# A change to a kernel

A Trainium2 kernel in Tile. Each change is traced through the code before it is run; then its result is given, and at the end why.

## The inputs

From the reference program:

~~~python
D_MODEL = 1024
BATCH = 1
SEQ = 256
DEPTH = 2
N_MIXERS = 2
CONV_WIDTH = 3
N_HEADS = 8
HEAD_DIM = 64
V_DIM = 2 * HEAD_DIM
ROPE_THETA = 500000.0
ROT_DIM = HEAD_DIM // 4
Q_BLOCK = 128
D_FF = 2816
N_EXPERTS = 8
TOP_K = 2
D_FF_EXPERT = 3584
RMS_EPS = 1e-6
N_CONV_LAYERS = (DEPTH + 1) // 2
N_ATTN_LAYERS = DEPTH // 2
kernel_name = 'hybrid_shortconv_diffattn_moe_encoder'
_drawn_inputs = setup_inputs
def setup_inputs(seed: int = 0) -> dict:
    key = jax.random.key(seed)
    ks = iter(jax.random.split(key, 32))
    D = D_MODEL
    QKV = 2 * N_HEADS * HEAD_DIM * 2 + N_HEADS * V_DIM
    def nrm(shape, scale):
        return jax.random.normal(next(ks), shape, jnp.float32) * scale
    def gain(shape):
        return 1.0 + 0.05 * jax.random.normal(next(ks), shape, jnp.float32)
    return {
        'x': jax.random.normal(next(ks), (BATCH, SEQ, D), jnp.float32),
        'positions': jnp.broadcast_to(jnp.arange(SEQ, dtype=jnp.int32), (BATCH, SEQ)),
        'norm_mix': gain((DEPTH, D)),
        'norm_ffn': gain((DEPTH, D)),
        'conv_in': nrm((N_CONV_LAYERS, D, 3 * D), D ** -0.5),
        'conv_w': nrm((N_CONV_LAYERS, CONV_WIDTH, D), CONV_WIDTH ** -0.5),
        'conv_out': nrm((N_CONV_LAYERS, D, D), D ** -0.5),
        'attn_in': nrm((N_ATTN_LAYERS, D, QKV), D ** -0.5),
        'q_norm': gain((N_ATTN_LAYERS, HEAD_DIM)),
        'k_norm': gain((N_ATTN_LAYERS, HEAD_DIM)),
        'lam_q1': nrm((N_ATTN_LAYERS, HEAD_DIM), 0.1),
        'lam_k1': nrm((N_ATTN_LAYERS, HEAD_DIM), 0.1),
        'lam_q2': nrm((N_ATTN_LAYERS, HEAD_DIM), 0.1),
        'lam_k2': nrm((N_ATTN_LAYERS, HEAD_DIM), 0.1),
        'subln': gain((N_ATTN_LAYERS, V_DIM)),
        'attn_out': nrm((N_ATTN_LAYERS, N_HEADS * V_DIM, D), (N_HEADS * V_DIM) ** -0.5),
        'ffn_w1': nrm((N_CONV_LAYERS, D, D_FF), D ** -0.5),
        'ffn_w3': nrm((N_CONV_LAYERS, D, D_FF), D ** -0.5),
        'ffn_w2': nrm((N_CONV_LAYERS, D_FF, D), D_FF ** -0.5),
        'router': nrm((N_ATTN_LAYERS, D, N_EXPERTS), D ** -0.5),
        'moe_w1': nrm((N_ATTN_LAYERS, N_EXPERTS, D, D_FF_EXPERT), D ** -0.5),
        'moe_w3': nrm((N_ATTN_LAYERS, N_EXPERTS, D, D_FF_EXPERT), D ** -0.5),
        'moe_w2': nrm((N_ATTN_LAYERS, N_EXPERTS, D_FF_EXPERT, D), D_FF_EXPERT ** -0.5),
    }
def setup_inputs(seed=0):
    import zlib
    import numpy as np
    out = dict(_drawn_inputs(seed))
    spreads = {}
    factors = {'lam_q1': 3.224, 'lam_k1': 8.0, 'lam_q2': 2.744, 'lam_k2': 5.128}
    for name, (base, spread) in spreads.items():
        noise = np.random.default_rng([zlib.crc32(name.encode()), seed]).standard_normal(out[name].shape)
        drawn = base * np.exp(spread * noise) if base else spread * noise
        out[name] = jnp.asarray(drawn.astype(out[name].dtype))
    for name, factor in factors.items():
        out[name] = (out[name] * factor).astype(out[name].dtype)
    return out
~~~

## The kernel

This version passes the check below.

~~~python
import math
from contextlib import ExitStack
import numpy as np
import concourse.bass as bass
import concourse.tile as tile
from concourse import mybir
from concourse.bass import ds
from concourse._compat import with_exitstack
F32 = mybir.dt.float32
F32R = mybir.dt.float32r
I32 = mybir.dt.int32
BF16 = mybir.dt.bfloat16
AF = mybir.ActivationFunctionType
OP = mybir.AluOpType
AX = mybir.AxisListType
ET = mybir.EngineType
PSUM = bass.MemoryType.PSUM
P = 128
D = 1024
KD = D // P
NT = 256
NB = NT // P
DFF = 2816
KF = DFF // P
NE = 8
DFE = 3584
KE = DFE // P
NH = 8
HD = 64
ROT = 16
THETA = 500000.0
EPS = 1e-6
LAMBDA_INIT = 0.8 - 0.6 * math.exp(-0.3 * 1)
UNIT = 2048
HALF = UNIT // 2
RAW = 8
SPL = 3
GB = 4
HB = 1
def _round12(v):
    m, e = math.frexp(v)
    return math.ldexp(round(m * 4096.0), e - 12)
def _turn_parts(n):
    from fractions import Fraction
    pi = Fraction(3141592653589793238462643383279502884197169399375105820974944592307816406286,
                  10 ** 75)
    c = 1 / (2 * pi)
    out = []
    for _ in range(n):
        v = _round12(float(c))
        out.append(v)
        c -= Fraction(v)
    return out
@with_exitstack
def kernel_body(ctx: ExitStack, tc: tile.TileContext, x_in, positions, norm_mix, norm_ffn, conv_in,
                       conv_w, conv_out, attn_in, q_norm, k_norm, lam_q1, lam_k1, lam_q2, lam_k2, subln,
                       attn_out, ffn_w1, ffn_w3, ffn_w2, router, moe_w1, moe_w3, moe_w2, out):
    nc = tc.nc
    V, S, T = nc.vector, nc.scalar, nc.tensor
    const = ctx.enter_context(tc.tile_pool(name="const", bufs=1))
    small = ctx.enter_context(tc.tile_pool(name="small", bufs=2))
    rawp = ctx.enter_context(tc.tile_pool(name="raw", bufs=RAW))
    splp = ctx.enter_context(tc.tile_pool(name="spl", bufs=2 * SPL))
    work = ctx.enter_context(tc.tile_pool(name="work", bufs=2))
    psum = ctx.enter_context(tc.tile_pool(name="psum", bufs=4, space=PSUM))
    def mm_bank(name="mm"):
        return psum.tile([P, 512], F32, name=name, tag="mm", bufs=4)
    def yd_bank(name="yd"):
        return psum.tile([P, 512], F32, name=name, tag="yd", bufs=2)
    def tp_bank(name="tp"):
        return psum.tile([P, 512], F32, name=name, tag="tp", bufs=2)
    def tok(b):
        return slice(b * P, (b + 1) * P)
    def bcast(ap, off, n):
        return bass.AP(tensor=ap.tensor, offset=ap.offset + off, ap=[[0, P], [1, n]])
    def split(hi, lo, src):
        S.activation(hi, src, AF.Copy)
        V.tensor_tensor(lo, src, hi.bitcast(F32), op=OP.subtract)
    class Stream:
        def __init__(self, units):
            self.units = units
            self.raw = {}
            self.spl = {}
            self.nd = 0
            self.ns = 0
            self.done = 0
        def dma_to(self, j):
            while self.nd <= min(j, len(self.units) - 1):
                src, nk, nf = self.units[self.nd]
                r = rawp.tile([P, UNIT], F32, name="raw", tag="raw")
                nc.sync.dma_start(r[:, :nk * nf].rearrange("p (k f) -> p k f", k=nk), src)
                self.raw[self.nd] = r
                self.nd += 1
        def split_to(self, j):
            while self.ns <= min(j, len(self.units) - 1):
                i = self.ns
                self.dma_to(i)
                _, nk, nf = self.units[i]
                n = nk * nf // 2
                r = self.raw.pop(i)
                parts = []
                for h in range(2):
                    hi = splp.tile([P, HALF], F32R, name="whi", tag="whi")
                    lo = splp.tile([P, HALF], F32R, name="wlo", tag="wlo")
                    split(hi[:, :n], lo[:, :n], r[:, h * n:(h + 1) * n])
                    parts.append([t[:, :n].rearrange("p (k f) -> p k f", k=nk // 2) for t in (hi, lo)])
                self.spl[i] = parts
                self.ns += 1
                self.dma_to(i + RAW)
        def get(self, i):
            self.split_to(i)
            return self.spl[i]
        def release(self, ahead=SPL):
            self.spl.pop(self.done)
            self.done += 1
            self.split_to(self.done - 1 + ahead)
    def cols(w, c0, cw, k0, nk):
        return (w[k0 * P:(k0 + nk) * P, c0:c0 + cw].rearrange("(k p) f -> p k f", p=P), nk, cw)
    def down_units(w, k0, k1):
        return [cols(w, 0, D, k, 2) for k in range(k0, k1, 2)]
    ci, co = conv_in[0], conv_out[0]
    f1, f3, f2 = ffn_w1[0], ffn_w3[0], ffn_w2[0]
    ai, ao = attn_in[0], attn_out[0]
    units = []
    for j in range(4):
        for part in (1, 2, 0):
            units.append(cols(ci, part * D + j * 256, 256, 0, KD))
    units += down_units(co, 0, KD)
    FCH = [(c0, min(512, DFF - c0)) for c0 in range(0, DFF, 512)]
    FPARTS = [(0, 3), (3, len(FCH))]
    for n0, n1 in FPARTS:
        for c0, cw in FCH[n0:n1]:
            nk = min(KD, UNIT // cw)
            for w in (f1, f3):
                for k0 in range(0, KD, nk):
                    units.append(cols(w, c0, cw, k0, nk))
        units += down_units(f2, 4 * n0, min(4 * n1, KF))
    for c0 in (0, 1024, 2048, 512, 1536, 2560):
        for k0 in (0, 4):
            units.append(cols(ai, c0, 512, k0, 4))
    units += down_units(ao, 0, KD)
    ECH = DFE // 512
    def expert_units(w1, w3, w2):
        us = []
        for n in range(ECH):
            for w in (w1, w3):
                for k0 in (0, 4):
                    us.append(cols(w, n * 512, 512, k0, 4))
            if n >= 1:
                us += down_units(w2, 4 * n - 4, 4 * n)
        return us + down_units(w2, KE - 4, KE)
    for e in range(NE):
        units += expert_units(moe_w1[0, e], moe_w3[0, e], moe_w2[0, e])
    st = Stream(units)
    x = const.tile([P, NB, D], F32)
    xf = x_in.rearrange("o (b p) d -> (o b) p d", p=P)
    outf = out.rearrange("o (b p) d -> (o b) p d", p=P)
    gains = {}
    def load_gain(key, ap, row):
        g = work.tile([P, D], F32, name="gain", tag="gain", bufs=1)
        nc.gpsimd.dma_start(g, bcast(ap, row * D, D))
        gains[key] = g
    phases = ctx.enter_context(ExitStack())
    hp = phases.enter_context(tc.tile_pool(name="hp", bufs=1))
    ph1 = ctx.enter_context(ExitStack())
    p1 = ph1.enter_context(tc.tile_pool(name="p1", bufs=1))
    jp = p1.tile([P, P], I32)
    nc.gpsimd.iota(jp, pattern=[[1, P]], base=0, channel_multiplier=-1)
    ident = const.tile([P, P], F32)
    V.tensor_scalar(ident, jp, 0.0, None, op0=OP.is_equal)
    nc.sync.dma_start(x[:, 0, :], xf[0])
    nc.sync.dma_start(x[:, 1, :], xf[1])
    load_gain("conv", norm_mix, 0)
    st.dma_to(0)
    rows = p1.tile([24, P], F32)
    nc.sync.dma_start(rows, conv_w.rearrange("o l (k p) -> (o l k) p", p=P))
    posi = p1.tile([P, NB], I32)
    nc.sync.dma_start(posi, positions.rearrange("o (b p) -> p (o b)", p=P))
    rows2 = p1.tile([3 + KD, P], F32)
    for c in range(2):
        nc.sync.dma_start(rows2[0:1, c * HD:(c + 1) * HD], q_norm)
        nc.sync.dma_start(rows2[1:2, c * HD:(c + 1) * HD], k_norm)
    nc.sync.dma_start(rows2[2:3, :], subln)
    nc.sync.dma_start(rows2[3:3 + KD, :], norm_ffn[1:2].rearrange("l (k p) -> (l k) p", p=P))
    grot = p1.tile([P, 2, ROT], F32)
    lams = p1.tile([P, 4, HD], F32)
    nc.sync.dma_start(grot[:, 0, :], bcast(q_norm, 0, ROT))
    nc.sync.dma_start(grot[:, 1, :], bcast(k_norm, 0, ROT))
    for i, a in enumerate((lam_q1, lam_k1, lam_q2, lam_k2)):
        nc.sync.dma_start(lams[:, i, :], bcast(a, 0, HD))
    rsb = p1.tile([P, KD, NE], F32)
    nc.sync.dma_start(rsb, router[0].rearrange("(k p) e -> p k e", p=P))
    st.dma_to(RAW - 1)
    warm = const.tile([P, 1], F32)
    V.memset(warm, 0.0)
    S.activation(warm, warm, AF.Silu)
    slot1 = const.tile([P, P], F32)
    nc.gpsimd.iota(slot1, pattern=[[1, P]], base=1, channel_multiplier=0, allow_small_or_imprecise_dtypes=True)
    jme = p1.tile([P, NE, NE], F32)
    nc.gpsimd.iota(jme, pattern=[[-1, NE], [1, NE]], base=0, channel_multiplier=0,
                   allow_small_or_imprecise_dtypes=True)
    lower = const.tile([P, NE, NE], F32)
    tri = const.tile([P, P], BF16)
    ones = const.tile([P, P], BF16)
    def rsqrt(m, n):
        def t_(name, dt=F32):
            return small.tile([P, n], dt, name=name, tag=f"{name}{n}")
        yi = t_("ry", I32)
        V.tensor_scalar(yi, m.bitcast(I32), -0.5, float(0x5f3759df), op0=OP.mult, op1=OP.add)
        y = yi.bitcast(F32)
        def times(out, a, c, y):
            if n == 1:
                V.scalar_tensor_tensor(out, a, c, y, op0=OP.mult if c is m else OP.add, op1=OP.mult)
            elif c is m:
                V.tensor_tensor(out, a, m, op=OP.mult)
                V.tensor_tensor(out, out, y, op=OP.mult)
            else:
                V.scalar_tensor_tensor(out, a, c, y, op0=OP.add, op1=OP.mult)
        r, p, q, y1 = t_("rt"), t_("rp"), t_("rq"), t_("rz")
        times(r, y, m, y)
        V.tensor_scalar(p, r, 0.375, -1.25, op0=OP.mult, op1=OP.add)
        V.tensor_tensor(q, p, r, op=OP.mult)
        times(y1, q, 1.875, y)
        r, p, y2 = t_("rt"), t_("rp"), t_("rz")
        times(r, y1, m, y1)
        V.tensor_scalar(p, r, -0.5, 1.5, op0=OP.mult, op1=OP.add)
        V.tensor_tensor(y2, p, y1, op=OP.mult)
        return y2
    ys = {}
    def squares(b, i, y, ss):
        c = slice(i * 512, (i + 1) * 512)
        S.activation(y[:, c], x[:, b, c], AF.Square, scale=D ** -0.5, accum_out=ss[:, i:i + 1])
    def norm_begin():
        return work.tile([P, D], F32, name="y", tag="y"), small.tile([P, 2], F32, name="ss", tag="ss")
    def norm_end(b, key, y, ss):
        m = small.tile([P, 1], F32, name="ms", tag="ms")
        V.tensor_scalar(m, ss[:, 0:1], ss[:, 1:2], EPS, op0=OP.add, op1=OP.add)
        rstd = rsqrt(m, 1)
        for i in range(2):
            c = slice(i * 512, (i + 1) * 512)
            V.scalar_tensor_tensor(y[:, c], x[:, b, c], rstd, gains[key][:, c], op0=OP.mult, op1=OP.mult)
        ys[b] = y
        return rstd
    def norm_pre(b, key):
        y, ss = norm_begin()
        for i in range(2):
            squares(b, i, y, ss)
        return norm_end(b, key, y, ss)
    def transpose4(src, c0=0):
        tp = tp_bank()
        for c in range(4):
            T.transpose(tp[:, c * P:(c + 1) * P], src[:, (c0 + c) * P:(c0 + c + 1) * P], ident)
        return tp.rearrange("p (c t) -> p c t", c=4)
    def norm_T(b, hh, hl):
        for q in range(2):
            c = slice(4 * q, 4 * q + 4)
            split(hh[:, c, tok(b)], hl[:, c, tok(b)], transpose4(ys[b], 4 * q))
    def proj(outs, xt, w, tsl, first, last, c0=0, cw=None):
        cw = cw or w[0][0].shape[2] // len(outs)
        nk = w[0][0].shape[1]
        for h, (hi, lo) in enumerate(w):
            for kk in range(nk):
                xh, xl, c = xt(h * nk + kk)
                a, l = xh[:, c, tsl], xl[:, c, tsl]
                for i, o in enumerate(outs):
                    T.matmul(o, lhsT=a, rhs=hi[:, kk, c0 + i * cw:c0 + (i + 1) * cw], start=first and h + kk == 0, stop=False)
                for i, o in enumerate(outs):
                    T.matmul(o, lhsT=a, rhs=lo[:, kk, c0 + i * cw:c0 + (i + 1) * cw], start=False, stop=False)
                for i, o in enumerate(outs):
                    T.matmul(o, lhsT=l, rhs=hi[:, kk, c0 + i * cw:c0 + (i + 1) * cw], start=False,
                             stop=last and h == 1 and kk == nk - 1)
    def whole(xh, xl, k0=0):
        return lambda k: (xh, xl, k0 + k)
    def chunked(tiles, k0):
        return lambda k: (*tiles[(k0 + k) // 4], (k0 + k) % 4)
    def order(n, lead_in, lead_out):
        lead_out = min(lead_out, n - lead_in)
        seq = []
        for i0, i1, step in ((0, lead_in, lead_in), (lead_in, n - lead_out, 1), (n - lead_out, n, lead_out)):
            for i in range(i0, i1, max(step, 1)):
                for b in range(NB):
                    seq += [(b, j) for j in range(i, i + step)]
        return seq
    def add_x(b, banks, halves=(0, 1)):
        for i in halves:
            bank = banks[i]
            V.tensor_tensor(x[:, b, i * 512:(i + 1) * 512], bank, x[:, b, i * 512:(i + 1) * 512], op=OP.add)
    class Down:
        def __init__(self, u0, nu, xt):
            self.u0, self.nu, self.xt = u0, nu, xt
            self.banks = {}
        def step(self, b, i):
            if i == 0:
                f = yd_bank if b == 0 else mm_bank
                self.banks[b] = [f("yd0"), f("yd1")]
            proj(self.banks[b], self.xt(2 * i), st.get(self.u0 + i), tok(b), i == 0, i == self.nu - 1)
            if i == self.nu - 1:
                add_x(b, self.banks[b])
            if b == NB - 1:
                st.release()
        def last(self, b, n, then=lambda half: None):
            for half in range(2):
                for i in range(self.nu - n, self.nu):
                    proj([self.banks[b][half]], self.xt(2 * i), st.get(self.u0 + i), tok(b), i == 0,
                         i == self.nu - 1, half * 512, 512)
                    if half == 1 and b == NB - 1 and i < self.nu - 1:
                        st.release()
                add_x(b, self.banks[b], (half,))
                then(half)
            if b == NB - 1:
                st.release()
    def hpair():
        return (hp.tile([P, KD, NT], F32R, name="hh", tag="hh"), hp.tile([P, KD, NT], F32R, name="hl", tag="hl"))
    later = prepare_attention(dict(nc=nc, V=V, S=S, T=T, const=const, p1=p1, posi=posi, grot=grot, lams=lams, rows2=rows2,
                                   ident=ident, tp_bank=tp_bank, rsb=rsb, jme=jme, lower=lower, jp=jp, tri=tri,
                                   ones=ones), got := {})
    def spare(n):
        for _ in range(n):
            next(later, None)
    with ph1:
        hh, hl = hpair()
        for b in range(NB):
            norm_pre(b, "conv")
        for b in range(NB):
            norm_T(b, hh, hl)
        st.split_to(SPL - 1)
        load_gain("ffn", norm_ffn, 0)
        tpc = tp_bank()
        T.transpose(tpc[:, 0:24], rows, ident[:24, :24])
        cw_col = const.tile([P, 24], F32)
        V.tensor_copy(cw_col, tpc[:, 0:24])
        def gtile():
            return (p1.tile([P, 4, NT], F32R, name="gh", tag="gh", bufs=GB),
                    p1.tile([P, 4, NT], F32R, name="gl", tag="gl", bufs=GB))
        def cproj(u):
            parts = st.get(u)
            bank = mm_bank()
            for m in range(2):
                o = bank[:, m * NT:(m + 1) * NT]
                for k in range(KD):
                    hi, lo = parts[k // 4]
                    w = hi[:, k % 4, m * P:(m + 1) * P]
                    T.matmul(o, lhsT=w, rhs=hh[:, k, :], start=k == 0, stop=False)
                    T.matmul(o, lhsT=w, rhs=hl[:, k, :], start=False, stop=False)
                    T.matmul(o, lhsT=lo[:, k % 4, m * P:(m + 1) * P], rhs=hh[:, k, :], start=False,
                             stop=k == KD - 1)
            st.release()
            return bank
        zt = {}
        for j in range(4):
            pc = cproj(3 * j)
            csb = work.tile([P, 512], F32, name="csb", tag="w0")
            S.activation(csb, pc, AF.Copy)
            spare(2)
            pv = cproj(3 * j + 1)
            u = p1.tile([P, 2, NT + 2], F32, name="u", tag="u")
            V.memset(u[:, :, 0:1], 0.0)
            V.memset(u[:, :, NT + 1:NT + 2], 0.0)
            V.tensor_tensor(u[:, :, 1:NT + 1], pv.rearrange("p (m t) -> p m t", m=2),
                            csb.rearrange("p (m t) -> p m t", m=2), op=OP.mult)
            cv = work.tile([P, 2, NT], F32, name="cv", tag="w1")
            for m in range(2):
                wc = [cw_col[:, jj * 8 + 2 * j + m:jj * 8 + 2 * j + m + 1] for jj in range(3)]
                V.tensor_scalar(cv[:, m, :], u[:, m, 0:NT], wc[0], None, op0=OP.mult)
                for jj in (1, 2):
                    V.scalar_tensor_tensor(cv[:, m, :], u[:, m, jj:jj + NT], wc[jj], cv[:, m, :],
                                           op0=OP.mult, op1=OP.add)
            spare(2)
            pb = cproj(3 * j + 2)
            z = work.tile([P, 2, NT], F32, name="z", tag="w0")
            V.tensor_tensor(z, pb.rearrange("p (m t) -> p m t", m=2), cv, op=OP.mult)
            if j % 2 == 0:
                zt[j // 2] = gtile()
            c = slice(2 * (j % 2), 2 * (j % 2) + 2)
            split(zt[j // 2][0][:, c, :], zt[j // 2][1][:, c, :], z)
            spare(2)
        u0 = 12
        def finish(dn, seq, key, nxt, hh, hl):
            for n, (b, i) in enumerate(seq):
                if b < HB and i >= dn.nu - 3:
                    if i == dn.nu - 1:
                        dn.last(b, 3)
                else:
                    dn.step(b, i)
                if i == dn.nu - 1:
                    norm_pre(b, key)
                    if b == 0:
                        norm_T(0, hh, hl)
                    else:
                        load_gain(*nxt)
        hh, hl = hpair()
        finish(Down(u0, 4, lambda k0: chunked(zt, k0)), order(4, 1, 3), "ffn", ("attn", norm_mix, 1), hh, hl)
        u0 += 4
        for part, (n0, n1) in enumerate(FPARTS):
            seq = []
            for n in range(n0, n1):
                nk = min(KD, UNIT // FCH[n][1])
                seq += [(n, which, k0, nk) for which in (1, 3) for k0 in range(0, KD, nk)]
            hb, s1b, gt = {}, {}, {}
            def ffn_unit(b, i):
                n, which, k0, nk = seq[i]
                cw = FCH[n][1]
                if k0 == 0:
                    hb[b] = mm_bank(f"h{which}")
                o = hb[b][:, :cw]
                proj([o], whole(hh, hl, k0), st.get(u0 + i), tok(b), k0 == 0, k0 + nk == KD)
                if b == NB - 1:
                    st.release()
                if k0 + nk < KD:
                    return
                if which == 1:
                    s1b[b] = work.tile([P, 512], F32, name="s1", tag="w0")
                    S.activation(s1b[b][:, :cw], o, AF.Silu)
                    return
                g = work.tile([P, 512], F32, name="g", tag="w1")
                V.tensor_tensor(g[:, :cw], o, s1b[b][:, :cw], op=OP.mult)
                m = cw // P
                tp = tp_bank()
                for c in range(m):
                    T.transpose(tp[:, c * P:(c + 1) * P], g[:, c * P:(c + 1) * P], ident)
                if n not in gt:
                    gt[n] = gtile()
                split(gt[n][0][:, :m, tok(b)], gt[n][1][:, :m, tok(b)],
                      tp[:, :cw].rearrange("p (c t) -> p c t", c=m))
            for j, (b, i) in enumerate(order(len(seq), SPL if part == 0 else 0, 0)):
                if part == 0 and j == 2:
                    norm_T(1, hh, hl)
                ffn_unit(b, i)
                spare(1)
            u0 += len(seq)
            k0, k1 = 4 * n0, min(4 * n1, KF)
            nu = (k1 - k0) // 2
            dn = Down(u0, nu, lambda k, k0=k0, gt=gt: chunked(gt, k0 + k))
            if part == 0:
                for b, i in order(nu, 0, 0):
                    dn.step(b, i)
                    spare(2)
            else:
                hh, hl = hpair()
                finish(dn, order(nu, 0, SPL), "attn", ("moe", norm_ffn, 1), hh, hl)
            u0 += nu
        spare(1000)
    rope_q, rope_k, gcol2, neglam, gsub, rg = got["all"]
    with ExitStack() as ph:
        p2 = ph.enter_context(tc.tile_pool(name="p2", bufs=1))
        qT = p2.tile([P, NH, NT], F32, name="qT")
        kz = p2.tile([P, NH, 2, NT], F32, name="kz", tag="kz")
        nc.gpsimd.memset(kz[0:HD, :, 1, :], 0.0)
        nc.gpsimd.memset(kz[HD:P, :, 0, :], 0.0)
        vt = {}
        qkb, qkn, ssd = {}, {}, {}
        qkv = [("q", 0), ("k", 0), ("v", 0), ("q", 1), ("k", 1), ("v", 1)]
        def qk_unit(b, i):
            name, j = qkv[i // 2]
            if i % 2 == 0:
                qkb[b, name, j] = mm_bank("qkv")
            bank = qkb[b, name, j]
            proj([bank], whole(hh, hl, 4 * (i % 2)), st.get(u0 + i), tok(b), i % 2 == 0, i % 2 == 1)
            if b == NB - 1:
                st.release()
            if i % 2 == 0:
                return
            if name == "v":
                if j == 0:
                    vt[b] = work.tile([P, D], F32, name="vt", tag="y")
                S.activation(vt[b][:, j * 512:(j + 1) * 512], bank, AF.Copy)
                return
            if (name, b) == ("q", 0):
                ssd[j] = small.tile([P, 32], F32, name="ss32", tag="ss32")
            t = p2.tile([P, 8, HD], F32, name="qkn", tag="t2k", bufs=6)
            S.activation(t.rearrange("p a d -> p (a d)"), bank, AF.Copy)
            sq = work.tile([P, 8, HD], F32, name="sq", tag="w0")
            S.activation(sq.rearrange("p a d -> p (a d)"), bank, AF.Square, scale=HD ** -0.5)
            o = 16 * b + (0 if name == "q" else 8)
            V.tensor_reduce(ssd[j][:, o:o + 8], sq, axis=AX.X, op=OP.add)
            qkn[b, name, j] = t
        def qk_norm(j):
            m = small.tile([P, 32], F32, name="m32", tag="m32")
            V.tensor_scalar(m, ssd[j], EPS, None, op0=OP.add)
            rstd = rsqrt(m, 32)
            H = ROT // 2
            for b in range(NB):
                for nm, o, (c, s) in (("q", 16 * b, rope_q), ("k", 16 * b + 8, rope_k)):
                    t = qkn[b, nm, j]
                    V.tensor_tensor(t, t, rstd[:, o:o + 8].unsqueeze(2).to_broadcast([P, 8, HD]), op=OP.mult)
                    r = p2.tile([P, 8, ROT], F32, name="rot", tag="rot")
                    rs = p2.tile([P, 8, ROT], F32, name="rots", tag="rots")
                    V.tensor_tensor(r, t[:, :, 0:ROT], c[:, b, None, :].to_broadcast([P, 8, ROT]), op=OP.mult)
                    V.tensor_tensor(rs[:, :, 0:H], t[:, :, H:ROT], s[:, b, None, 0:H].to_broadcast([P, 8, H]),
                                    op=OP.mult)
                    V.tensor_tensor(rs[:, :, H:ROT], t[:, :, 0:H], s[:, b, None, H:ROT].to_broadcast([P, 8, H]),
                                    op=OP.mult)
                    V.tensor_tensor(t[:, :, 0:ROT], r, rs, op=OP.add)
        def qk_T(b, j):
            h = slice(4 * j, 4 * j + 4)
            tv = transpose4(qkn.pop((b, "q", j)).rearrange("p a d -> p (a d)"))
            S.activation(qT[:, h, tok(b)], tv, AF.Copy, scale=gcol2[:, 0:1])
            tv = transpose4(qkn.pop((b, "k", j)).rearrange("p a d -> p (a d)"))
            for c in range(2):
                r = slice(c * HD, (c + 1) * HD)
                S.activation(kz[r, h, c, tok(b)], tv[r], AF.Copy, scale=gcol2[r, 1:2])
        steps = [(b, h) for h0 in (0, 4) for b in range(NB) for h in range(h0, h0 + 4)]
        av, pr, an, osb, oss = {}, {}, {}, {}, {}
        def scores(i):
            b, h = steps[i]
            sc = mm_bank("sc")
            T.matmul(sc, lhsT=qT[:, h, tok(b)], rhs=kz[:, h].rearrange("p c k -> p (c k)"), start=True, stop=True)
            s3 = sc.rearrange("p (c k) -> p c k", c=2)
            nmx = small.tile([P, 2], F32, name="nmx", tag="nmx")
            V.tensor_reduce(nmx, s3, axis=AX.X, op=OP.max, negate=True)
            p = p2.tile([P, 2, NT], F32, name="p", tag="t2k", bufs=6)
            sm = small.tile([P, 2], F32, name="sm", tag="sm", bufs=4)
            for c in range(2):
                S.activation(p[:, c, :], s3[:, c, :], AF.Exp, bias=nmx[:, c:c + 1], accum_out=sm[:, c:c + 1])
            pr[i] = (p, sm)
        def weigh(i):
            p, sm = pr.pop(i)
            r = small.tile([P, 2], F32, name="r", tag="r", bufs=4)
            V.reciprocal(r, sm)
            w = small.tile([P, 1], F32, name="w", tag="w")
            V.scalar_tensor_tensor(w, r[:, 1:2], sm[:, 0:1], neglam, op0=OP.mult, op1=OP.mult)
            a = p2.tile([P, NT], F32, name="a", tag="a", bufs=2)
            V.scalar_tensor_tensor(a, p[:, 1, :], w, p[:, 0, :], op0=OP.mult, op1=OP.add)
            an[i] = (a, r)
        def weights_T(i):
            a, r = an.pop(i)
            tp = tp_bank()
            for kb in range(NB):
                T.transpose(tp[:, kb * P:(kb + 1) * P], a[:, kb * P:(kb + 1) * P], ident)
            aT = p2.tile([P, NT], F32, name="aT", tag="aT", bufs=2)
            S.activation(aT, tp[:, :NT], AF.Copy)
            av[i] = (aT, r, tp)
        def attend(i):
            b, h = steps[i]
            aT, r, tp = av.pop(i)
            o = tp[:, NT:2 * NT]
            for kb in range(NB):
                T.matmul(o[:, :P], lhsT=aT[:, kb * P:(kb + 1) * P], rhs=vt[kb][:, h * P:(h + 1) * P],
                         start=kb == 0, stop=kb == NB - 1)
            q, c = b, h // 4
            if h % 4 == 0:
                osb[b, c] = work.tile([P, 4, P], F32, name="osb", tag="w1")
                oss[b, c] = small.tile([P, 4], F32, name="os", tag="os")
            ob = osb[b, c]
            S.activation(ob[:, h % 4, :], o[:, :P], AF.Copy, scale=r[:, 0:1])
            S.activation(o[:, P:2 * P], ob[:, h % 4, :], AF.Square, accum_out=oss[b, c][:, h % 4:h % 4 + 1])
            if h % 4 == 3:
                m = small.tile([P, 4], F32, name="m4", tag="m4")
                V.tensor_scalar(m, oss[b, c], 1.0 / P, EPS, op0=OP.mult, op1=OP.add)
                rstd = rsqrt(m, 4)
                V.tensor_tensor(ob, ob, rstd.unsqueeze(2).to_broadcast([P, 4, P]), op=OP.mult)
        def o_T(b, q):
            tv = transpose4(osb.pop((b, q)).rearrange("p c e -> p (c e)"))
            o = oh[:, 4 * q:4 * q + 4, tok(b)]
            S.activation(o, tv, AF.Copy, scale=gsub)
            V.scalar_tensor_tensor(ol[:, 4 * q:4 * q + 4, tok(b)], tv, gsub, o.bitcast(F32), op0=OP.mult,
                                   op1=OP.subtract)
        def step(i):
            weights_T(i)
            if i + 1 < 16:
                weigh(i + 1)
            for n in (i + 2,):
                if n < 16:
                    scores(n)
            if i >= 1:
                attend(i - 1)
        for j, (b, i) in enumerate(order(6, SPL, 0)):
            if j == 2:
                norm_T(1, hh, hl)
            qk_unit(b, i)
            if (b, i) == (1, 3):
                qk_norm(0)
        qk_unit(0, 6)
        qk_unit(1, 6)
        qk_T(0, 0)
        qk_T(1, 0)
        scores(0)
        scores(1)
        weigh(0)
        for j, (b, i) in enumerate(order(5, 0, 0)):
            qk_unit(b, i + 7)
            if (b, i + 7) == (1, 9):
                qk_norm(1)
            if 1 <= j < 7:
                step(j - 1)
        u0 += 12
        oh, ol = hpair()
        o_T(0, 0)
        qk_T(0, 1)
        qk_T(1, 1)
        down = Down(u0, 4, lambda k0: whole(oh, ol, k0))
        for i in range(6, 16):
            step(i)
            if i == 9:
                o_T(1, 0)
            if i == 13:
                o_T(0, 1)
        attend(15)
        for i in range(3):
            down.step(0, i)
        down.step(1, 0)
        down.step(0, 3)
        o_T(1, 1)
        rstds = {}
        xt = p2.tile([P, NH, 2, NT], F32, name="xt", tag="kz").rearrange("p h c k -> p (h c k)")
        logit = const.tile([P, NB, NE], F32, name="logit")
        sel1 = const.tile([P, NB, NE], F32, name="sel1")
        sel = const.tile([P, NB, NE], BF16, name="sel")
        lgs, nrm = {}, {}
        def route_half(b, q):
            if q == 0:
                lgs[b] = yd_bank("lg")
                nrm[b] = norm_begin()
            lg = lgs[b]
            o = (b * KD + 4 * q) * P
            S.activation(xt[:, o:o + 512].rearrange("p (c t) -> p c t", c=4),
                         transpose4(x[:, b, :], 4 * q), AF.Copy)
            squares(b, q, *nrm[b])
            for k in range(4 * q, 4 * q + 4):
                o = (b * KD + k) * P
                T.matmul(lg[:, :NE], lhsT=xt[:, o:o + P], rhs=rg[:, k, :], start=k == 0, stop=k == KD - 1)
        def rank_block(b):
            V.tensor_copy(logit[:, b, :], lgs[b][:, :NE])
            lj = logit[:, b, None, :].to_broadcast([P, NE, NE])
            le = logit[:, b, :].unsqueeze(2).to_broadcast([P, NE, NE])
            gt = small.tile([P, NE, NE], F32, name="gt", tag="gt", bufs=2)
            eq = small.tile([P, NE, NE], F32, name="eq", tag="eq", bufs=2)
            V.tensor_tensor(eq, lj, le, op=OP.is_equal)
            V.tensor_tensor(gt, lj, le, op=OP.is_gt)
            V.tensor_tensor(eq, eq, lower, op=OP.mult)
            V.tensor_tensor(gt, gt, eq, op=OP.add)
            rank = small.tile([P, NE], F32, name="rank", tag="rank", bufs=2)
            V.tensor_reduce(rank, gt, axis=AX.X, op=OP.add)
            V.tensor_scalar(sel[:, b, :], rank, 1.5, None, op0=OP.is_lt)
            V.tensor_scalar(sel1[:, b, :], rank, 0.5, None, op0=OP.is_lt)
        for q in range(2):
            route_half(0, q)
        rank_block(0)
        rstds[0] = norm_end(0, "moe", *nrm[0])
        down.last(1, 3, lambda q: route_half(1, q))
        rank_block(1)
        rstds[1] = norm_end(1, "moe", *nrm[1])
        u0 += 4
    phases.close()
    p3 = ctx.enter_context(tc.tile_pool(name="p3", bufs=1))
    hm = ys
    def bc(t):
        return t.unsqueeze(2).to_broadcast([P, NB, NE])
    def small2(name):
        return p3.tile([P, NB], F32, name=name)
    def small8(name):
        return p3.tile([P, NB, NE], F32, name=name)
    pp = tp_bank("pos")
    T.matmul(pp[:, 0:NE], lhsT=tri, rhs=sel[:, 0, :], start=True, stop=True)
    T.matmul(pp[:, NE:2 * NE], lhsT=ones, rhs=sel[:, 0, :], start=True, stop=False)
    T.matmul(pp[:, NE:2 * NE], lhsT=tri, rhs=sel[:, 1, :], start=False, stop=True)
    posm = small8("posm")
    V.scalar_tensor_tensor(posm, pp[:, :2 * NE].rearrange("p (b e) -> p b e", b=NB), 1.0, sel, op0=OP.add,
                           op1=OP.mult)
    def one_hot(e, slots):
        pe = p3.tile([P, NB, P], F32, name="pe", tag="pe", bufs=2)
        for b in range(NB):
            V.tensor_scalar(pe[:, b, :], slots, posm[:, b, e:e + 1], None, op0=OP.is_equal)
        return pe
    def gather(pe):
        xh = p3.tile([P, KD, P], F32R, name="xh", tag="xh", bufs=2)
        xl = p3.tile([P, KD, P], F32R, name="xl", tag="xl", bufs=2)
        for q in range(2):
            tp = tp_bank()
            for c in range(4):
                k = 4 * q + c
                for b in range(NB):
                    T.matmul(tp[:, c * P:(c + 1) * P], lhsT=hm[b][:, k * P:(k + 1) * P], rhs=pe[:, b, :],
                             start=b == 0, stop=b == NB - 1)
            split(xh[:, 4 * q:4 * q + 4, :], xl[:, 4 * q:4 * q + 4, :], tp.rearrange("p (c t) -> p c t", c=4))
        return xh, xl
    comb = small8("comb")
    def gates():
        m1, m2 = small2("m1"), small2("m2")
        V.tensor_reduce(m1, logit, axis=AX.X, op=OP.max)
        rest = small8("rest")
        V.scalar_tensor_tensor(rest, sel1, -3.0e38, logit, op0=OP.mult, op1=OP.add)
        V.tensor_reduce(m2, rest, axis=AX.X, op=OP.max)
        dm = small2("dm")
        V.tensor_tensor(dm, m2, m1, op=OP.subtract)
        e2 = small2("e2")
        for b in range(NB):
            S.activation(e2[:, b:b + 1], dm[:, b:b + 1], AF.Exp, scale=rstds[b])
        g1 = small2("g1")
        V.tensor_scalar(g1, e2, 1.0, None, op0=OP.add)
        V.reciprocal(g1, g1)
        g2 = small2("g2")
        V.tensor_tensor(g2, e2, g1, op=OP.mult)
        sel2 = small8("sel2")
        V.tensor_tensor(sel2, sel, sel1, op=OP.subtract)
        V.tensor_tensor(comb, sel1, bc(g1), op=OP.mult)
        V.tensor_tensor(sel2, sel2, bc(g2), op=OP.mult)
        V.tensor_tensor(comb, comb, sel2, op=OP.add)
    cmaxi = p3.tile([P, 1], I32, name="cmaxi")
    def count_max():
        cn = tp_bank("cnt")
        for b in range(NB):
            T.matmul(cn[:, :NE], lhsT=ones, rhs=sel[:, b, :], start=b == 0, stop=b == NB - 1)
        cmax = p3.tile([P, 1], F32, name="cmax")
        V.tensor_reduce(cmax, cn[:, :NE], axis=AX.X, op=OP.max)
        V.tensor_copy(cmaxi, cmax)
    def route_back(pe, e):
        tp = tp_bank()
        for b in range(NB):
            T.transpose(tp[:, b * P:(b + 1) * P], pe[:, b, :], ident)
        for b in range(NB):
            T.matmul(tp[:, NB * P:NB * P + 1], lhsT=pe[:, b, :], rhs=comb[:, b, e:e + 1], start=b == 0,
                     stop=b == NB - 1)
        pT = p3.tile([P, NT], F32R, name="pT", tag="pT", bufs=2)
        S.activation(pT, tp[:, :NT], AF.Copy)
        gate = p3.tile([P, 1], F32, name="gate", tag="gate", bufs=2)
        V.tensor_copy(gate, tp[:, NT:NT + 1])
        return pT, gate
    def expert(s, u0, xh, xl, hooks=()):
        hooks = dict(hooks)
        full = slice(0, P)
        gt = {}
        u = u0
        yb = []
        def after():
            s.release()
            if u - u0 in hooks:
                hooks[u - u0]()
        def down(n):
            nonlocal u
            if n == 0:
                yb.extend([yd_bank("y0"), yd_bank("y1")])
            for i in range(2):
                proj(yb, chunked(gt, 4 * n + 2 * i), s.get(u), full, n + i == 0, (n, i) == (ECH - 1, 1))
                u += 1
                after()
        for n in range(ECH):
            h1, h3 = mm_bank("h1"), mm_bank("h3")
            for which, bank in ((1, h1), (3, h3)):
                for half in range(2):
                    proj([bank], whole(xh, xl, 4 * half), s.get(u), full, half == 0, half == 1)
                    u += 1
                    if which == 1 and half == 1:
                        s1 = work.tile([P, 512], F32, name="s1", tag="w0")
                        S.activation(s1, h1, AF.Silu)
                    if which == 3 and half == 1:
                        g = work.tile([P, 512], F32, name="g", tag="w1")
                        V.tensor_tensor(g, h3, s1, op=OP.mult)
                        gt[n] = (p3.tile([P, 4, P], F32R, name="gh3", tag="gh", bufs=3),
                                 p3.tile([P, 4, P], F32R, name="gl3", tag="gl", bufs=3))
                        split(*gt[n], transpose4(g))
                    after()
            if n >= 1:
                down(n - 1)
        down(ECH - 1)
        return u, yb
    def scale_y(yb, gate):
        yh = p3.tile([P, D], F32R, name="yh", tag="yh")
        yl = p3.tile([P, D], F32R, name="yl", tag="yl")
        for i in range(2):
            c = slice(i * 512, (i + 1) * 512)
            S.activation(yh[:, c], yb[i], AF.Copy, scale=gate)
            V.scalar_tensor_tensor(yl[:, c], yb[i], gate, yh[:, c].bitcast(F32), op0=OP.mult, op1=OP.subtract)
        return yh, yl
    def scatter(pT, yh, yl, b, bank_of=yd_bank, store=False):
        for i in range(2):
            c = slice(i * 512, (i + 1) * 512)
            bank = bank_of("sct")
            T.matmul(bank, lhsT=pT[:, tok(b)], rhs=yh[:, c], start=True, stop=False)
            T.matmul(bank, lhsT=pT[:, tok(b)], rhs=yl[:, c], start=False, stop=True)
            V.tensor_tensor(x[:, b, c], bank, x[:, b, c], op=OP.add)
            if store:
                nc.sync.dma_start(outf[b][:, c], x[:, b, c])
    pe = one_hot(0, slot1)
    xh, xl = gather(pe)
    last = None
    for e in range(NE):
        box = {}
        def back(b, last=last):
            if last is not None:
                scatter(*last, b)
        def early(e=e):
            if e == 0:
                gates()
                count_max()
        def hot(e=e, pe=pe):
            box["back"] = route_back(pe, e)
            if e + 1 < NE:
                box["pe"] = one_hot(e + 1, slot1)
        def ahead(e=e):
            if e + 1 < NE:
                box["x"] = gather(box["pe"])
        u0, yb = expert(st, u0, xh, xl, {1: early, 2: lambda: back(0), 4: lambda: back(1), 30: hot, 33: ahead})
        pT, gate = box["back"]
        yh, yl = scale_y(yb, gate)
        last = (pT, yh, yl)
        if e + 1 < NE:
            pe, (xh, xl) = box["pe"], box["x"]
    for b in range(NB):
        scatter(*last, b, mm_bank, store=True)
    flag = nc.values_load(cmaxi[0:1, 0:1], min_val=0, max_val=NT)
    with tc.If(flag > P):
        slots = p3.tile([P, P], F32, name="slots2")
        V.tensor_scalar(slots, slot1, float(P), None, op0=OP.add)
        with tc.For_i(0, NE, 1) as ei:
            w1e = moe_w1[0, ds(ei, 1)].rearrange("o k f -> (o k) f")
            w3e = moe_w3[0, ds(ei, 1)].rearrange("o k f -> (o k) f")
            w2e = moe_w2[0, ds(ei, 1)].rearrange("o k f -> (o k) f")
            s2 = Stream(expert_units(w1e, w3e, w2e))
            pe2 = one_hot(0, slots)
            xh2, xl2 = gather(pe2)
            pT2, gate2 = route_back(pe2, 0)
            _, yb2 = expert(s2, 0, xh2, xl2)
            yh2, yl2 = scale_y(yb2, gate2)
            for b in range(NB):
                scatter(pT2, yh2, yl2, b)
            for t in (posm, comb):
                sh = p3.tile([P, NB, NE], F32, name="sh", tag="sh")
                V.tensor_copy(sh, t)
                V.tensor_copy(t[:, :, 0:NE - 1], sh[:, :, 1:NE])
        for b in range(NB):
            nc.sync.dma_start(outf[b], x[:, b, :])
def prepare_attention(g, got):
    nc, V, S, T = g["nc"], g["V"], g["S"], g["T"]
    rsb, jme, lower, jp, tri, ones = (g[n] for n in ("rsb", "jme", "lower", "jp", "tri", "ones"))
    p1, const, posi, grot, lams, rows2 = g["p1"], g["const"], g["posi"], g["grot"], g["lams"], g["rows2"]
    H = ROT // 2
    freq = p1.tile([P, H], F32, name="freq")
    for i in range(H):
        V.memset(freq[:, i:i + 1], float(np.float32(THETA ** (-2 * i / ROT))))
    yield
    posf = p1.tile([P, NB], F32, name="posf")
    V.tensor_copy(posf, posi)
    yield
    def t16(name):
        return p1.tile([P, NB, H], F32, name=name)
    ang = t16("ang")
    V.tensor_tensor(ang, posf.unsqueeze(2).to_broadcast([P, NB, H]),
                    freq[:, None, :].to_broadcast([P, NB, H]), op=OP.mult)
    yield
    a1r = p1.tile([P, NB, H], F32R, name="a1r")
    V.tensor_copy(a1r, ang)
    yield
    a1 = a1r.bitcast(F32)
    a2 = t16("a2")
    V.tensor_tensor(a2, ang, a1, op=OP.subtract)
    turns = t16("turns")
    V.memset(turns, 0.0)
    yield
    it = p1.tile([P, NB, H], I32, name="it")
    ft, r = t16("ft"), t16("r")
    def whole(t):
        V.tensor_copy(it, t)
        yield
        V.tensor_copy(ft, it)
        yield
        V.tensor_tensor(t, t, ft, op=OP.subtract)
        yield
    for c in _turn_parts(6):
        for a in (a1, a2):
            V.tensor_scalar(r, a, c, None, op0=OP.mult)
            yield
            yield from whole(r)
            V.tensor_tensor(turns, turns, r, op=OP.add)
            yield
    yield from whole(turns)
    def wrap(t):
        V.tensor_scalar(ft, t, 0.5, None, op0=OP.is_gt)
        yield
        V.tensor_tensor(t, t, ft, op=OP.subtract)
        yield
        V.tensor_scalar(ft, t, -0.5, None, op0=OP.is_lt)
        yield
        V.tensor_tensor(t, t, ft, op=OP.add)
        yield
    yield from wrap(turns)
    ct = t16("ct")
    V.tensor_scalar(ct, turns, 0.25, None, op0=OP.add)
    yield
    yield from wrap(ct)
    sin, cos = t16("sin"), t16("cos")
    S.activation(sin, turns, AF.Sin, scale=2 * math.pi)
    S.activation(cos, ct, AF.Sin, scale=2 * math.pi)
    yield
    yield
    tabs = []
    for i in range(2):
        c = const.tile([P, NB, ROT], F32, name=f"cos{i}")
        s = const.tile([P, NB, ROT], F32, name=f"sin{i}")
        ga = grot[:, i, None, 0:H].to_broadcast([P, NB, H])
        gb = grot[:, i, None, H:ROT].to_broadcast([P, NB, H])
        V.tensor_tensor(c[:, :, 0:H], cos, ga, op=OP.mult)
        V.tensor_tensor(c[:, :, H:ROT], cos, gb, op=OP.mult)
        V.scalar_tensor_tensor(s[:, :, 0:H], sin, -1.0, gb, op0=OP.mult, op1=OP.mult)
        V.tensor_tensor(s[:, :, H:ROT], sin, ga, op=OP.mult)
        tabs.append((c, s))
        yield
    V.memset(rows2[0:2, 0:ROT], 1.0)
    V.memset(rows2[0:2, HD:HD + ROT], 1.0)
    V.tensor_scalar(rows2[0:1, :], rows2[0:1, :], HD ** -0.5, None, op0=OP.mult)
    yield
    tp = g["tp_bank"]()
    R = rows2.shape[0]
    T.transpose(tp[:, 0:R], rows2, g["ident"][:R, :R])
    gcol2 = const.tile([P, R], F32, name="gcol2")
    V.tensor_copy(gcol2, tp[:, 0:R])
    yield
    rg = const.tile([P, KD, NE], F32, name="rg")
    V.tensor_tensor(rg, rsb, gcol2[:, 3:R].unsqueeze(2).to_broadcast([P, KD, NE]), op=OP.mult)
    yield
    V.tensor_scalar(lower, jme, 0.0, None, op0=OP.is_lt)
    yield
    V.tensor_scalar(tri, jp, 0.0, None, op0=OP.is_gt)
    yield
    V.memset(ones, 1.0)
    yield
    gsub = const.tile([P, 1], F32, name="gsub")
    V.tensor_scalar(gsub, gcol2[:, 2:3], 1.0 - LAMBDA_INIT, None, op0=OP.mult)
    yield
    lj = p1.tile([P, HD], F32, name="lj")
    ls = p1.tile([P, 2], F32, name="ls")
    for i in range(2):
        V.scalar_tensor_tensor(lj, lams[:, 2 * i, :], 1.0, lams[:, 2 * i + 1, :], op0=OP.mult, op1=OP.mult,
                               accum_out=ls[:, i:i + 1])
        yield
    le = p1.tile([P, 2], F32, name="le")
    S.activation(le, ls, AF.Exp)
    neglam = const.tile([P, 1], F32, name="neglam")
    V.tensor_tensor(neglam, le[:, 1:2], le[:, 0:1], op=OP.subtract)
    yield
    V.tensor_scalar(neglam, neglam, -LAMBDA_INIT, None, op0=OP.add)
    got["all"] = (tabs[0], tabs[1], gcol2, neglam, gsub, rg)
    yield
_INS = ['x', 'positions', 'norm_mix', 'norm_ffn', 'conv_in', 'conv_w', 'conv_out', 'attn_in', 'q_norm', 'k_norm',
        'lam_q1', 'lam_k1', 'lam_q2', 'lam_k2', 'subln', 'attn_out', 'ffn_w1', 'ffn_w3', 'ffn_w2', 'router',
        'moe_w1', 'moe_w3', 'moe_w2']
_OUTS = [((1, 256, 1024), 'float32')]
def kernel(**inputs):
    import concourse.bacc as _bacc
    import concourse.tile as _tile
    from concourse import mybir as _mybir
    from concourse.bass_utils import run_bass_kernel_spmd as _run
    nc = _bacc.Bacc("TRN2", target_bir_lowering=False, num_devices=1)
    arrays, args = {}, []
    for name in _INS:
        a = np.ascontiguousarray(inputs[name])
        arrays[f"in_{name}_dram"] = a
        args.append(nc.dram_tensor(f"in_{name}_dram", a.shape, _mybir.dt.from_np(a.dtype), kind="ExternalInput").ap())
    for i, (shape, dtype) in enumerate(_OUTS):
        dt = _mybir.dt.from_np(np.dtype(dtype))
        args.append(nc.dram_tensor(f"out_{i}_dram", shape, dt, kind="ExternalOutput").ap())
    with _tile.TileContext(nc) as tc:
        kernel_body(tc, *args)
    r = _run(nc, [arrays], core_ids=[0])
    return r.results[0]["out_0_dram"]
~~~

## The check

Each version is built for the chip and then run in the instruction-level simulator with its race detector on. The run must end, and the outputs must be finite and agree with the reference within bounds. A version can fail by a data race, a semaphore race, a deadlock, NaN or inf, wrong values, a read of memory that it has not written, or a refusal by the build. The simulator fills memory that was never written with NaN and refuses most reads of bytes that still belong to an earlier tile. Tile gives a tile its slot at its first write; tiles of one tag take their slots in the order in which the code first writes them, while other ready work may be reordered; a deadlock over slots is found when the kernel is built. The race detector takes semaphore waits and drains, with what follows from them, as order. Queue order serves between TensorE's matmuls and transposes, except in the row-tile case below; on another engine it does not order a compute instruction's write after an earlier compute instruction's read, whatever the distance. It also counts as data races, when nothing orders them, two engines on one PSUM bank and 32-partition quadrant, reads included; two matmuls from different row tiles of one tiling mode into one bank and quadrant; and two Pool instructions in which different Q7 cores both read or both write the same 16 partitions, the cores being counted from each operand's start partition. A wait on an engine's compute instruction covers its earlier compute instructions. Most reads of SBUF or PSUM bytes last written under another tensor's name are refused, padding included.

## Change 1, to the kernel above

~~~diff
--- before.py
+++ after.py
@@ -202,7 +202,7 @@
     lower = const.tile([P, NE, NE], F32)
     tri = const.tile([P, P], BF16)
     ones = const.tile([P, P], BF16)
-    def rsqrt(m, n):
+    def rsqrt(m, n, out=None):
         def t_(name, dt=F32):
             return small.tile([P, n], dt, name=name, tag=f"{name}{n}")
         yi = t_("ry", I32)
@@ -221,7 +221,7 @@
         V.tensor_scalar(p, r, 0.375, -1.25, op0=OP.mult, op1=OP.add)
         V.tensor_tensor(q, p, r, op=OP.mult)
         times(y1, q, 1.875, y)
-        r, p, y2 = t_("rt"), t_("rp"), t_("rz")
+        r, p, y2 = t_("rt"), t_("rp"), t_("ry2") if out is None else out
         times(r, y1, m, y1)
         V.tensor_scalar(p, r, -0.5, 1.5, op0=OP.mult, op1=OP.add)
         V.tensor_tensor(y2, p, y1, op=OP.mult)
@@ -232,20 +232,19 @@
         S.activation(y[:, c], x[:, b, c], AF.Square, scale=D ** -0.5, accum_out=ss[:, i:i + 1])
     def norm_begin():
         return work.tile([P, D], F32, name="y", tag="y"), small.tile([P, 2], F32, name="ss", tag="ss")
-    def norm_end(b, key, y, ss):
+    def rstd_of(ss, out=None):
         m = small.tile([P, 1], F32, name="ms", tag="ms")
         V.tensor_scalar(m, ss[:, 0:1], ss[:, 1:2], EPS, op0=OP.add, op1=OP.add)
-        rstd = rsqrt(m, 1)
+        return rsqrt(m, 1, out)
+    def norm_pre(b, key):
+        y, ss = norm_begin()
+        for i in range(2):
+            squares(b, i, y, ss)
+        rstd = rstd_of(ss)
         for i in range(2):
             c = slice(i * 512, (i + 1) * 512)
             V.scalar_tensor_tensor(y[:, c], x[:, b, c], rstd, gains[key][:, c], op0=OP.mult, op1=OP.mult)
         ys[b] = y
-        return rstd
-    def norm_pre(b, key):
-        y, ss = norm_begin()
-        for i in range(2):
-            squares(b, i, y, ss)
-        return norm_end(b, key, y, ss)
     def transpose4(src, c0=0):
         tp = tp_bank()
         for c in range(4):
@@ -601,7 +600,8 @@
         down.step(1, 0)
         down.step(0, 3)
         o_T(1, 1)
-        rstds = {}
+        rstdm = const.tile([P, NB], F32, name="rstdm")
+        rstds = [rstdm[:, b:b + 1] for b in range(NB)]
         xt = p2.tile([P, NH, 2, NT], F32, name="xt", tag="kz").rearrange("p h c k -> p (h c k)")
         logit = const.tile([P, NB, NE], F32, name="logit")
         sel1 = const.tile([P, NB, NE], F32, name="sel1")
@@ -619,6 +619,8 @@
             for k in range(4 * q, 4 * q + 4):
                 o = (b * KD + k) * P
                 T.matmul(lg[:, :NE], lhsT=xt[:, o:o + P], rhs=rg[:, k, :], start=k == 0, stop=k == KD - 1)
+            c = slice(q * 512, (q + 1) * 512)
+            V.tensor_tensor(nrm[b][0][:, c], x[:, b, c], gains["moe"][:, c], op=OP.mult)
         def rank_block(b):
             V.tensor_copy(logit[:, b, :], lgs[b][:, :NE])
             lj = logit[:, b, None, :].to_broadcast([P, NE, NE])
@@ -635,15 +637,18 @@
             V.tensor_scalar(sel1[:, b, :], rank, 0.5, None, op0=OP.is_lt)
         for q in range(2):
             route_half(0, q)
-        rank_block(0)
-        rstds[0] = norm_end(0, "moe", *nrm[0])
-        down.last(1, 3, lambda q: route_half(1, q))
+        def routing(half):
+            route_half(1, half)
+            if half == 0:
+                rank_block(0)
+                rstd_of(nrm[0][1], rstds[0])
+        down.last(1, 3, routing)
+        rstd_of(nrm[1][1], rstds[1])
         rank_block(1)
-        rstds[1] = norm_end(1, "moe", *nrm[1])
         u0 += 4
     phases.close()
     p3 = ctx.enter_context(tc.tile_pool(name="p3", bufs=1))
-    hm = ys
+    hm = [nrm[b][0] for b in range(NB)]
     def bc(t):
         return t.unsqueeze(2).to_broadcast([P, NB, NE])
     def small2(name):
@@ -657,10 +662,13 @@
     posm = small8("posm")
     V.scalar_tensor_tensor(posm, pp[:, :2 * NE].rearrange("p (b e) -> p b e", b=NB), 1.0, sel, op0=OP.add,
                            op1=OP.mult)
-    def one_hot(e, slots):
+    def one_hot(e, slots, scale=None):
         pe = p3.tile([P, NB, P], F32, name="pe", tag="pe", bufs=2)
         for b in range(NB):
-            V.tensor_scalar(pe[:, b, :], slots, posm[:, b, e:e + 1], None, op0=OP.is_equal)
+            if scale:
+                V.tensor_scalar(pe[:, b, :], slots, posm[:, b, e:e + 1], scale[b], op0=OP.is_equal, op1=OP.mult)
+            else:
+                V.tensor_scalar(pe[:, b, :], slots, posm[:, b, e:e + 1], None, op0=OP.is_equal)
         return pe
     def gather(pe):
         xh = p3.tile([P, KD, P], F32R, name="xh", tag="xh", bufs=2)
@@ -771,8 +779,10 @@
             V.tensor_tensor(x[:, b, c], bank, x[:, b, c], op=OP.add)
             if store:
                 nc.sync.dma_start(outf[b][:, c], x[:, b, c])
+    xh, xl = gather(one_hot(0, slot1, rstds))
+    for b in range(NB):
+        S.activation(hm[b], hm[b], AF.Copy, scale=rstds[b])
     pe = one_hot(0, slot1)
-    xh, xl = gather(pe)
     last = None
     for e in range(NE):
         box = {}
~~~

### Trace

1. Hunks in order.
 - `rsqrt` gains `out=None`.
 - Its last result leaves tag `rz{n}` for a new `small` tag `ry2{n}`, or goes into `out`.
 - `norm_end` splits: `rstd_of(ss, out)` is new, and `norm_pre` takes in the multiply by gain and rstd.
 - `rstdm` [P, 2] F32 appears in `const`, and `rstds` becomes two column views.
 - `route_half` now writes `x * gains["moe"]` into its half of the `y` tile.
 - `rank_block(0)` and its rstd move into `routing(0)`, after `route_half(1, 0)`. For b=1 the rstd comes before `rank_block(1)`.
 - `hm` becomes the two `nrm` tiles.
 - `one_hot` takes an optional `scale`.
 - Expert 0 gathers with a scaled one-hot, then `hm` is scaled in place on ScalarE, then a plain `pe` is built.

2. Parsing of `r, p, y2 = t_("rt"), t_("rp"), t_("ry2") if out is None else out`. Could the conditional swallow the whole tuple? It binds tighter than the comma, so the right side has three elements and only the third is conditional. The `out` parameter of `times` is local to `times`, and `c is m` still compares with the outer `m`. With n=1, `V.tensor_tensor(y2, p, y1, op=OP.mult)` writes a [P,1] column from [P,1] inputs, all F32 in SBUF. Shapes agree.

3. Slots of the rsqrt tags, two each. `rz1` now holds only y1, read by `times(r, y1, m, y1)` and the last multiply. `ry21` holds y2, read by the two gain multiplies in `norm_pre`. `ry232` is read throughout `qk_norm` and `ry24` once in `attend`. A third call waits for readers already issued ahead of it. No cycle arises.

4. Space, tightest in the p2 phase, in bytes per partition with small tiles padded to 32.
 - `const` before the change: 8192+512+32+512+256+256+256+96+512+64+256+32+32+64+64+32 = 11168.
 - `small` before the change: rsqrt tags 320+1280+320, `ss` and `ms` 128, `ss32` and `m32` 512, `nmx` 64, `sm` 128, `r` 128, `w` 64, `os` and `m4` 128, `gt` and `eq` 1024, `rank` 64, giving 4160.
 - raw 65536, spl 49152, work 20480, hp 16384.
 - p2: 8192+16384+12288+1024+2048+2048 = 41984.
 
 The sum is 208864. The change adds 64+256+64 for `ry2` and 32 for `rstdm`, giving 209280. The Trainium skill's SBUF page gives about 208 KiB usable, 212992. About 3.7 KiB remains. The p3 phase drops hp and p2 and is smaller.

5. `route_half(0, q)` for q=0 and q=1. `squares` has ScalarE write junk squares to `y[:, c]` and a sum to `ss[:, q]`. Then VectorE writes `nrm[b][0][:, c]` over the same 512 columns. Is the write after write ordered? Both go through the same tile under one name, so Tile tracks the overlap and gives VectorE a wait on ScalarE. The square values have no reader, and the product wins. After q=0 and q=1 all 1024 columns hold x times gain.

6. Who holds `gains["moe"]`? `load_gain(*nxt)` with `("moe", norm_ffn, 1)` runs in the second `finish` at b=1. The tag `gain` has one slot and no later load exists, so the slot still belongs to that tile.

7. For b=1, `down.last` does `add_x(b, self.banks[b], (half,))` and then `then(half)`. At half 0, `routing(0)` reads x[:, 1, 0:512]: `transpose4(x[:, 1, :], 0)` covers chunks 0 to 3, and the new multiply uses columns 0:512. At half 1 both use 512:1024, after the second add. No half is read before its residual.

8. Held resources under the moved `rank_block(0)`. Tag `yd` has two banks: `lg0` takes the first after Down's b=0 `add_x`, and `lg1` the second. At `routing(0)` both live, and `rank_block(0)` reads `lg0` while TensorE may write `lg1`, a different bank. Down's b=1 banks carry tag `mm`. Could a third yd tile be needed before `rank_block(0)`? The next is expert 0's `y0`, long after both rank blocks. `ss` has two slots for two live tiles. `y` also has two: they replace `vt[0]` and `vt[1]`, whose last readers are in `attend(15)`, already issued. No later `y` tile is requested, so `hm` remains valid.

9. `rstdm`. Column 0 is written in `routing(0)`, column 1 by `rstd_of(nrm[1][1], rstds[1])` after both half sums exist. Readers are the scaled `one_hot`, the ScalarE scaling and `gates`, all later in code and under the same tensor name. No byte is read unwritten.

10. `one_hot(0, slot1, rstds)`: `if scale:` tests a two-element list, so true. The instruction has two pointer scalars, `posm[:, b, 0:1]` and `scale[b]`. The Vector page of the Trainium skill demands one dtype for both; both are F32. The result is rstd where slot equals position, otherwise 0.

11. Values. Expert 0's gather gives the sum over tokens of (x·g)·(one-hot·rstd), which is x·g·rstd of the selected token. Both matmul operands remain plain F32, the same kind as in the logit product, so only rounding moves. Expert 1 onward reads `hm` after `S.activation(hm[b], hm[b], AF.Copy, scale=rstds[b])`, hence x·g·rstd with an unscaled one-hot. `route_back(pe, 0)` must have ones, not rstd: `pe` is rebuilt by `one_hot(0, slot1)` first. The overflow branch also calls `one_hot(0, slots)` unscaled on scaled `hm`. Each use carries the factor once.

12. Hazard of the in-place scaling. Expert 0's 32 matmuls read `hm`, then ScalarE rewrites it. Queue order across engines gives nothing, but Tile's access history yields the write-after-read wait. Later gathers get the read-after-write wait. The in-place activation has identical input and output patterns.

13. `pe` tag, two slots: scaled tile in slot 0, plain tile in slot 1, expert 1's tile at hook 30 back in slot 0. The scaled tile's last reader is the first gather, issued earlier. Expert 2's tile takes slot 1 after `route_back(pe, 0)`. No wait points forward.

14. Forecast: no fault was found on any path. The riskiest new access is the in-place ScalarE rewrite of `hm` between expert 0's gather and the rest; it closes because the tile keeps one name, so Tile orders it both ways, and `pe = one_hot(0, slot1)` restores plain ones before `route_back`. The version is expected to pass.

Verdict before the run: it passes the check (chance of passing: 93 in 100).

### Result

The version passed the check.

## Why change 1 passed

A near version deadlocked:

~~~text
DeadlockException: Deadlock detected!
Tile whi_4250 (needed by I-4252, InstActivation from kernel.py::77) is waiting for a slot of tag 'whi' (without tag= or offset=, a tile's tag is its name) of pool 'spl' (bufs=6); all of that tag's slots are held by whi_4107, whi_4111, whi_4123, whi_4127, whi_4152, whi_4156.
Tile rz_4176 (needed by I-4179, InstTensorTensor from kernel.py::227) is waiting for a slot of tag 'rz1' of pool 'small' (bufs=2); all of that tag's slots are held by rz_4097, rz_4169.
[cut]
~~~

From that version to this one:

~~~diff
--- before.py
+++ after.py
@@ -203,5 +203,5 @@
     tri = const.tile([P, P], BF16)
     ones = const.tile([P, P], BF16)
-    def rsqrt(m, n):
+    def rsqrt(m, n, out=None):
         def t_(name, dt=F32):
             return small.tile([P, n], dt, name=name, tag=f"{name}{n}")
@@ -222,5 +222,5 @@
         V.tensor_tensor(q, p, r, op=OP.mult)
         times(y1, q, 1.875, y)
-        r, p, y2 = t_("rt"), t_("rp"), t_("rz")
+        r, p, y2 = t_("rt"), t_("rp"), t_("ry2") if out is None else out
         times(r, y1, m, y1)
         V.tensor_scalar(p, r, -0.5, 1.5, op0=OP.mult, op1=OP.add)
@@ -233,8 +233,8 @@
     def norm_begin():
         return work.tile([P, D], F32, name="y", tag="y"), small.tile([P, 2], F32, name="ss", tag="ss")
-    def rstd_of(ss):
+    def rstd_of(ss, out=None):
         m = small.tile([P, 1], F32, name="ms", tag="ms")
         V.tensor_scalar(m, ss[:, 0:1], ss[:, 1:2], EPS, op0=OP.add, op1=OP.add)
-        return rsqrt(m, 1)
+        return rsqrt(m, 1, out)
     def norm_pre(b, key):
         y, ss = norm_begin()
@@ -601,5 +601,6 @@
         down.step(0, 3)
         o_T(1, 1)
-        rstds = {}
+        rstdm = const.tile([P, NB], F32, name="rstdm")
+        rstds = [rstdm[:, b:b + 1] for b in range(NB)]
         xt = p2.tile([P, NH, 2, NT], F32, name="xt", tag="kz").rearrange("p h c k -> p (h c k)")
         logit = const.tile([P, NB, NE], F32, name="logit")
@@ -641,7 +642,7 @@
             if half == 0:
                 rank_block(0)
-                rstds[0] = rstd_of(nrm[0][1])
+                rstd_of(nrm[0][1], rstds[0])
         down.last(1, 3, routing)
-        rstds[1] = rstd_of(nrm[1][1])
+        rstd_of(nrm[1][1], rstds[1])
         rank_block(1)
         u0 += 4
~~~

It could most easily have broken at the slots of tag `rz1` (bufs=2) during block 1's rstd. `rstdm`, with `rstd_of(nrm[0][1], rstds[0])`, keeps it right: both long-lived values live in `const` and the rsqrt temporaries drain.

The near version kept block 0's y2 as `rstds[0]` in `rz1`. The message shows the tag held by rz_4097 and rz_4169 while rz_4176 waits; by write order these are likely `rstds[0]`, block 1's y1 and block 1's y2. Releasing `rstds[0]` needs `S.activation(hm[b], hm[b], AF.Copy, scale=rstds[b])` for b=0. That write must follow the first gather's reads of `hm[0]`. On TensorE those interleave with matmuls on `pe[:, 1, :]`, which needs `rstds[1]`, the waiting tile. The `whi` line is likely a consequence.

The rule, from the message and the task: a tile gets its slot at first write, once a slot of its tag is free; here `rstds[0]` holds one until its readers are done. The starting kernel also held `rstds[0]` in `rz1`, but its readers, `norm_end(0, ...)` and the Exp in `gates`, need nothing from `rstds[1]`, so they could run first. The separate tag `ry2` alone: not run.

On a chip. No chip run of this version is shown, and a pass in the simulator leaves that open.

The trace in hindsight. No single step decided it. Step 3 counted the `rz1` slots and rightly ended "No cycle arises", but named only short-lived readers. Step 9 checked `rstdm` only for writes before reads; neither says that the column prevents a slot cycle. Step 12 had the write-after-read edge on `hm` without linking it to a slot.

Step 12 is false in "Expert 0's 32 matmuls": `gather` issues 2·4·2 = 16, eight per `hm` tile. Step 4's sum, 209280, recounts correctly, but the room is about 3,500 bytes, not "About 3.7 KiB".

The pass settles that the build found space and that the in-place scaling is ordered in the simulator.

To carry over. When a change makes a per-block result from a two-slot temporary tag scale data in place after a step that needs both blocks' results, list all its readers and check that none of them depends on a tile of the same tag that must wait for its slot.
